# A change to a kernel

A Trainium2 kernel in raw Bass. Each change is traced through the code before it is run; then its result is given, and at the end why.

## The inputs

From the reference program:

~~~python
D_MODEL = 1024
BATCH = 1
SEQ = 256
DEPTH = 2
GRID_W = 64
CTX_LEN = 256
N_EVEN = (DEPTH + 1) // 2
N_ODD = DEPTH // 2
EPS = 1e-6
ROPE_HEAD_DIM = 64
ROPE_FREQS = ROPE_HEAD_DIM // 4
ROPE_BASE = 10000.0
SC_WIDTH = D_MODEL // 2
DA_HEADS = 4
DA_HEAD_DIM = ROPE_HEAD_DIM
DA_V_DIM = 2 * DA_HEAD_DIM
DA_QK_WIDTH = DA_HEADS * 2 * DA_HEAD_DIM
DA_WIDTH = DA_HEADS * DA_V_DIM
Q_BLOCK = 128
EVEN_SPLITS = (SC_WIDTH, 2 * SC_WIDTH, 3 * SC_WIDTH, 3 * SC_WIDTH + DA_QK_WIDTH, 3 * SC_WIDTH + 2 * DA_QK_WIDTH)
EVEN_IN = 3 * SC_WIDTH + 2 * DA_QK_WIDTH + DA_WIDTH
EVEN_OUT = SC_WIDTH + DA_WIDTH
POOL_WINDOWS = (2, 4, 8, 16)
POOL_RADII = tuple(w // 2 for w in POOL_WINDOWS)
POOL_GROUPS = 4
POOL_WIDTH = D_MODEL // 2
POOL_GROUP_DIM = POOL_WIDTH // POOL_GROUPS
RET_HEADS = 4
RET_QK_DIM = ROPE_HEAD_DIM
RET_V_DIM = 2 * RET_QK_DIM
RET_QK_WIDTH = RET_HEADS * RET_QK_DIM
RET_WIDTH = RET_HEADS * RET_V_DIM
RET_CHUNK = 128
ODD_OUT = POOL_WIDTH + RET_WIDTH
TOP_K = 4
def setup_inputs(seed=0):
    out = dict(first_inputs(seed))
    for name, value in second_inputs(seed + 1).items():
        if name != "x":
            out[name + "_2"] = value
    return out
def setup_inputs(seed=0):
    import zlib
    import numpy as np
    out = dict(_drawn_inputs(seed))
    spreads = {}
    factors = {'da_q_norm': 5.52,
     'da_k_norm': 4.811,
     'da_lq1': 7.666,
     'da_lk1': 8.0,
     'da_lq2': 6.449,
     'da_lk2': 8.0,
     'da_subln_g': 2.728,
     'pool_scale': 3.641,
     'ret_gn_g': 6.269,
     'ffn_conv_b': 8.0,
     'g_post_mix_2': 2.937,
     'attn_norm_w_2': 2.945,
     'hgrn_lb_2': 3.703,
     'hgrn_norm_w_2': 6.402,
     'g_post_ffn_2': 4.393,
     'b_router_2': 4.231,
     'b_gu_2': 8.0,
     'b_down_2': 8.0}
    for name, (base, spread) in spreads.items():
        noise = np.random.default_rng([zlib.crc32(name.encode()), seed]).standard_normal(out[name].shape)
        drawn = base * np.exp(spread * noise) if base else spread * noise
        out[name] = __import__('jax').numpy.asarray(drawn.astype(out[name].dtype))
    for name, factor in factors.items():
        out[name] = (out[name] * factor).astype(out[name].dtype)
    return out
~~~

## The kernel

This version passes the check below. Parts that the changes do not touch are left out, as marked.

~~~python
from contextlib import ExitStack
import numpy as np
import concourse.bass as bass
from concourse import mybir
ALU = mybir.AluOpType
ACT = mybir.ActivationFunctionType
AX = mybir.AxisListType
F32 = mybir.dt.float32
I32 = mybir.dt.int32
P = 128
D = 1024
DC = D // P
S = 256
T2 = 512
FFN = 2816
FC = FFN // P
EPS = 1e-6
LAM0 = 0.2
NE = 32
# ... lines 20 to 25 stand in the diff
VEC = [("cin", 16), ("c2", 8), ("mod_b0", 48), ("mod_b1", 48), ("mod_b2", 48),
       ("n1_0", 8), ("n2_0", 8), ("n1_1", 8), ("n2_1", 8), ("scw", 12), ("qg", 1), ("kg", 1),
       ("lq1", 1), ("lk1", 1), ("lq2", 1), ("lk2", 1), ("subln", 1),
       ("pscale", 4), ("decf", 4), ("decb", 4), ("gng", 1),
       ("fcw_0", 66), ("fcw_1", 66), ("fcb_0", 22), ("fcb_1", 22),
       ("gpm", 8), ("gqm", 8), ("anw", 4), ("hlb", 8), ("hnw", 4), ("gpf", 8), ("gqf", 8),
# ... lines 32 to 36 left out
def offsets(spec):
    at, out = 0, {}
# ... lines 39 to 42 left out
VOFF, NV = offsets(VEC)
TOFF, NT = offsets(TAB)
# ... lines 45 to 80 left out
def program(nc, xin, vec, tab, late, brouter, mod_w, ev_w_in, ev_w_out, od_w_in, od_w_out, pool_w,
            ffn_w_up, ffn_w_down, w_ada, w_in2, w_out2, w_router, w_gu, w_down, out):
    with ExitStack() as ctx:
        def sb(name, shape, dt=F32):
            return ctx.enter_context(nc.sbuf_tensor(name, shape, dt))
        def sem(name):
            return ctx.enter_context(nc.semaphore(name))
        wring = sb("wring", [P, RING, SLOT])
        xT = sb("xT", [P, DC, T2])
        hT = sb("hT", [P, DC, T2])
        big = sb("big", [P, 24, T2])
        tmp = sb("tmp", [P, 6, T2])
# ... lines 93 to 103 left out
        bank = [ctx.enter_context(nc.psum_tensor(f"bank{i}", [P, 512], F32)) for i in range(8)]
        def V(name, a=0, b=None):
            at, n = VOFF[name]
            return vecs[:, at + a:at + (n if b is None else b)]
        def V1(name, i=0):
            return V(name, i, i + 1)
        def C(name, a=0, b=None):
            at, n = TOFF[name]
# ... lines 112 to 127 left out
        bank_free = [sem(f"bank_free{i}") for i in range(8)]
        w_full = [sem(f"w_full{i}") for i in range(RING)]
        w_used = sem("w_used")
        names = {}
        def G(name):
            if name not in names:
                names[name] = sem(name)
            return names[name]
        turn = {}
# ... lines 137 to 142 stand in the diff
            return bank[b]
        def freed(eng, key):
            b, n = turn[key]
            eng.wait_ge(bank_free[b], n + 1)
        def release(ins, key):
            ins.then_inc(bank_free[turn[key][0]], 1)
        block = ctx.enter_context(nc.Block())
        def colsrc(w, c0, n=256, k0=0, k1=8):
            return (w[128 * k0:128 * k1, c0:c0 + n].rearrange("(k p) n -> p k n", p=P), (k1 - k0) * n)
        UNITS = [(h, qt) for h in range(4) for qt in range(4)]
        A2 = [(0, (0, 2, 4, 6)), (0, (1, 3, 5, 7)), (1, (0, 2)), (1, (1, 3)), (1, (4, 6)), (1, (5, 7))]
        NORM = [(0, 0, T2), (0, 3, T2), (1, 0, T2), (1, 3, S), (2, 0, S), (2, 3, S)]
# ... lines 155 to 213 left out
        gate = big[:, 13, 64:128].rearrange("p (t e) -> p t e", t=2)
# ... lines 215 to 218 left out
        cum = big[:, 13, 384:416]
        rt = big[:, 13, 416:512]
        le = big[:, 14, 0:NE]
        le2 = big[:, 14, NE:2 * NE]
        col = big[:, 14, 2 * NE:2 * NE + 3]
# ... lines 224 to 229 stand in the diff
                for j in range(2)}
        IN_NORM = {1: (1, 5), 2: (2, 0), 3: (2, 3), 4: (2, 4)}
        MOD_ORDER = [(m, part) for m in range(3) for part in range(6)]
        @block.tensor
        def _(pe):
            pending = [0]
            def mm(o, l, r, start, stop, inc=None):
                ins = pe.matmul(o, l, r, start=start, stop=stop, skip_group_check=True)
                if inc is not None:
                    ins.then_inc(inc, 1)
                elif pending[0]:
                    ins.then_inc(w_used, 1)
                    pending[0] -= 1
                return ins
            def claim(key, b=None):
                if b is None:
                    b = ringbank[0] % 4
                    ringbank[0] += 1
                turn[key] = (b, turns[b])
                if turns[b]:
                    pe.wait_ge(bank_free[b], turns[b])
# ... lines 251 to 260 stand in the diff
                bk, fl = claim(key)
                for i, s in enumerate(srcs):
                    waits(i)
                    last = i == len(srcs) - 1
                    mm(bk[:, 0:s.shape[-1]], mat, s, i == 0, last, fl if last else None)
            def norm(n):
                T = NORM[n][2]
                stat(("stat", n), ones, [hT[:, c, 0:T] for c in range(DC)],
                     lambda c: pe.wait_ge(G("x_squared"), DC * n + c + 1))
                if n in IN_NORM:
                    modulation(*IN_NORM[n])
            seen = [0]
            def hwait(n, c):
                if DC * n + c + 1 > seen[0]:
                    seen[0] = DC * n + c + 1
                    pe.wait_ge(G("h_ready"), seen[0])
            def modulation(m, part):
                w = (mod_w[0], mod_w[1], w_ada[0])[m].rearrange("(p t) n -> p t n", t=8)
                bk, fl = claim(("mr", m, part), 7)
                for s in range(4):
                    ws = slot((w[:, 2 * s:2 * s + 2, D * part:D * part + D], 2048)).rearrange("p (k n) -> p k n", k=2)
                    for k in range(2):
                        t = 2 * s + k
                        for g in range(4):
                            mm(bk[32 * g:32 * g + 32, 0:256], cs[:, t, :], ws[:, k, 256 * g:256 * g + 256],
                               t == 0, t == 7, fl if t == 7 and g == 3 else None)
                    done()
            def turn_rows(m, part):
                freed(pe, ("mr", m, part))
                bk, fl = claim(("mod", m, part), 6 if m == 0 else 7)
                for i in range(2):
                    ins = pe.transpose(bk[:, P * i:P * i + P], rows[:, part % 2, P * i:P * i + P], ident)
                ins.then_inc(fl, 1)
            def project(keys, src, n, T, wait=True, first=0, tok0=0):
                ws = slot(src).rearrange("p (k n) -> p k n", k=8)
                for cc, key in enumerate(keys):
                    bk, fl = claim(key)
                    for k in range(DC):
                        if wait:
                            hwait(n, k)
                        mm(bk[:, 0:T], ws[:, k, P * cc:P * cc + P], hT[:, k, tok0:tok0 + T],
                           k == 0, k == DC - 1, fl if k == DC - 1 else None)
                done()
            def project_rows(tag, w, c0, n, tiles, cols=range(2)):
                for s in cols:
                    ws = slot(colsrc(w, c0 + 256 * s)).rearrange("p (k n) -> p k n", k=8)
                    for tt in tiles:
                        bk, fl = claim((tag, s, tt))
                        for k in range(DC):
                            hwait(n, k)
# ... lines 311 to 317 stand in the diff
                    for g in range(ng):
                        k0, k1 = 8 * g, min(8 * g + 8, len(srcs))
                        ws = slot(colsrc(w, 256 * pair, 256, k0, k1)).rearrange("p (k n) -> p k n", n=256)
                        for cc in range(2):
                            for k in range(k0, k1):
                                if pair == 0 and cc == 0:
                                    waits(k)
# ... lines 325 to 330 stand in the diff
                norm(n)
                for jj in range(FC // 2):
                    project([("fa", l, 2 * jj + i) for i in range(2)], colsrc(ffn_w_up[l], 256 * jj), n, T)
                    project([("fb", l, 2 * jj + i) for i in range(2)], colsrc(ffn_w_up[l], FFN + 256 * jj), n, T)
                    if jj == 0:
# ... lines 336 to 341 stand in the diff
            modulation(0, 0)
            turn_rows(0, 0)
            modulation(0, 1)
            turn_rows(0, 1)
            bk, fl = claim("lam")
            pe.wait_ge(G("lam_prod"), 1)
            mm(bk[:, 0:2], ones[0:64, :], sm[0:64, 0:2], True, True, fl)
# ... lines 349 to 394 left out
            def fill(u, held):
                ws = held.rearrange("p (k n) -> p k n", k=8)
# ... lines 397 to 407 left out
            for u in range(len(UNITS) + 2):
                if u < len(UNITS):
                    scores(u)
                    if u == 0:
                        held = slot(colsrc(win, 2560 + 256))
                    elif u >= 4 and u % 2 == 0:
                        part, j = FILL[u]
                        held = slot(colsrc(win, 512 * part + P * j))
                    fill(u, held)
                    if u == 3 or (u >= 4 and u % 2):
                        done()
                if u in MOD_U:
                    modulation(1, MOD_U.index(u))
                if u - 1 in MOD_U:
                    turn_rows(1, MOD_U.index(u - 1))
                if 1 <= u <= len(UNITS):
                    turn_p(u - 1)
                if u >= 2:
# ... lines 426 to 434 stand in the diff
            turn_rows(*IN_NORM[2])
            project([("rq", 0), ("rq", 1)], colsrc(win, 512), 2, S)
            project_rows("v1", win, 1024, 2, range(4))
            for i in range(4):
                key = ("rk", i) if i < 2 else ("rq", i - 2)
                freed(pe, key)
                bk, fl = claim(("rrot", i))
                mm(bk[:, 0:S], rotm, RK[i][:, 0:S] if i < 2 else RQ[i - 2], True, True, fl)
# ... lines 443 to 476 left out
            ws = slot((pool_w[0].rearrange("g c d -> c g d"), 512))
# ... lines 478 to 515 left out
            def a_pv(pair):
# ... lines 517 to 520 left out
                for i in range(len(hs)):
                    for kt in range(qt + 1):
                        for u, (bk, fl) in zip(pair, bks):
                            h = A2[u][1][i]
                            q0 = 64 * (h % 2)
                            at = P * (i * (qt + 1) + kt)
                            last = i == len(hs) - 1 and kt == qt
# ... lines 528 to 590 left out
            contract("wo2", w_out2[0], CAT2, S, lambda k: pe.wait_ge(G("cat2"), k + 1))
# ... lines 592 to 605 left out
            for k in range(DC):
                s = k % 4
                hwait(5, k)
# ... lines 609 to 634 left out
            mm(bk[:, 0:2 * (MAXB + 1)], ones, diag, True, True, fl)
            pe.wait_ge(G("gates"), 1)
            bk, fl = claim("gt")
            for tt in range(2):
                mm(bk[0:NE, P * tt:P * tt + P], gate[:, tt, :], ident, tt == 0, tt == 1, fl if tt else None)
            freed(pe, ("bd", 1))
            freed(pe, "gt")
            for i in range(4):
                bk, fl = claim(("acc", i), i)
                for c in (2 * i, 2 * i + 1):
# ... lines 645 to 654 stand in the diff
                    ins.then_inc(inc, 1)
            def halves(bk, i):
                return bk[CAP * i:CAP * i + CAP, :]
            def kchunk(x, k):
                at = P * (k % 4) + CAP * (k // 4)
                return x[:, at:at + CAP]
            def gather(sels, inc):
                pe.wait_ge(G("m_sel"), sels)
                for tt in range(2):
                    for i in range(2):
                        last = tt == 1 and i == 1
                        xmm(halves(bank[7], i), SEL[:, tt, :], H2[:, tt, T2 * i:T2 * i + T2], tt == 0, tt == 1,
                            G("m_rows") if last else inc if (tt == 0 and i == 0) else None)
# ... lines 668 to 671 left out
            def bias():
# ... lines 673 to 675 left out
            def gate_up(ts, e, first=None):
                for t in ts:
                    ws = wslot(t, e)
# ... lines 679 to 687 left out
            def down(e):
                for s in range(4):
                    ws = wslot(GUC + s, e).rearrange("p (j n) -> p j n", j=2)
                    for j in range(2):
                        k = 2 * s + j
                        for i in range(2):
                            last = j == 1 and i == 1
# ... lines 695 to 703 left out
            for b in range(4, 8):
                pe.wait_ge(bank_free[b], turns[b])
# ... lines 706 to 756 left out
        def _(act):
            chain = [0]
            def link(ins):
                chain[0] += 1
                ins.then_inc(G("act_chain"), 1)
                act.wait_ge(G("act_chain"), chain[0])
            def A(o, i, f, **kw):
                return act.activation(o, i, f, **kw)
# ... lines 765 to 772 left out
            def norm_root(n, ready):
                m, part, T = NORM[n]
                if n in (0, 2, 4):
                    logs()
                for c in range(DC):
                    ready(c)
                    A(hT[:, c, 0:T], xT[:, c, 0:T], ACT.Square).then_inc(G("x_squared"), 1)
                rstd(("stat", n), tmp[:, 0, 0:T], D, T).then_inc(G("rstd"), 1)
            def norm_affine(n):
                m, part, T = NORM[n]
                act.wait_ge(G("gsc"), n + 1)
                for c in range(DC):
                    act.wait_ge(G("x_scaled"), DC * n + c + 1)
                    for hf in range(T // S):
                        ins = A(hT[:, c, S * hf:S * hf + S], hT[:, c, S * hf:S * hf + S], ACT.Identity,
                                scale=gsc[:, n, c, hf:hf + 1], bias=modv[:, m, 8 * part + c, hf:hf + 1])
                    ins.then_inc(G("h_ready"), 1)
                if n in IN_NORM:
                    take_rows(*IN_NORM[n])
            def norm(n, ready):
                norm_root(n, ready)
                norm_affine(n)
            def ffn(l, T):
                for j in range(FC):
                    bk = full(act, ("fa", l, j))
                    if j >= 4:
                        freed(act, ("fb", l, j - 4))
                    A(tmp[:, j % 4, 0:T], bk[:, 0:T], ACT.Identity, scale=V1(f"fcw_{l}", FC + j),
                      bias=V1(f"fcb_{l}", j)).then_inc(G("ffn_mid"), 1)
                    if j % 2:
# ... lines 803 to 808 stand in the diff
                if i >= 2:
                    full(act, ("mod", *MOD_ORDER[i - 2]))
                release(A(rows[:, part % 2, :], bk[:, 0:256], ACT.Copy), ("mr", m, part))
            act.dma_start(vecs[:, :], vec).then_inc(G("vecs_in"), 16)
            act.dma_start(tabs[:, :], tab).then_inc(G("tabs_in"), 16)
            act.wait_ge(G("vecs_in"), 16)
            act.wait_ge(G("cs_zero"), 1)
            A(cs[:, :, 0:2], V("cin").rearrange("p (t w) -> p t w", w=2), ACT.Silu)
            A(cs[:, :, 2], V("c2"), ACT.Silu).then_inc(G("cond"), 1)
# ... lines 818 to 827 left out
            def qk_rstd(c):
                if c >= 2:
                    act.wait_ge(G("qk_norm"), c - 1)
                rstd(("qks", c), tmp[:, 2 + c % 2, :], 64, T2).then_inc(G("qk_rstd"), 1)
# ... lines 832 to 846 left out
            def exps(u):
# ... lines 848 to 852 left out
                for m in range(2):
                    bk = full(act, ("s", u, m))
                    release(A(tmp[:, 2 * (u % 2) + m, 0:w], bk[:, 0:w], ACT.Exp, scale=0.125,
                              bias=sm[:, 8 + 8 * (u % 2) + m:9 + 8 * (u % 2) + m],
# ... lines 857 to 882 left out
                if u >= 2:
                    copy_o(u - 2)
            freed(act, ("o", len(UNITS) - 1))
            full(act, ("g", 0, 3))
            for h in range(4):
                A(hT[:, h, :], Oh(h), ACT.Square).then_inc(G("o_squared"), 1)
# ... lines 889 to 895 stand in the diff
            link(A(sm[:, 24:32], sm[:, 24:32], ACT.Copy, scale=-1.0))
            def decay(h):
                if h:
                    act.wait_ge(G("rd_done"), h)
                else:
                    act.wait_ge(G("dist"), 1)
                A(RD[h], DISTF, ACT.Exp, scale=sm[:, 24 + h:25 + h])
                A(EXPB, DISTB, ACT.Exp, scale=sm[:, 28 + h:29 + h]).then_inc(G("decays"), 1)
            decay(0)
            for i in range(2):
                bk = full(act, ("rk", i))
                release(A(RK[i], bk[:, :], ACT.Copy), ("rk", i))
# ... lines 908 to 956 left out
            for h in range(4):
# ... lines 958 to 961 left out
                A(CAT2[4 + h], CAT2[4 + h], ACT.Exp, scale=-1.0).then_inc(G("exp_b"), 1)
# ... lines 963 to 967 left out
            def a_exp(u):
# ... lines 969 to 972 left out
                for i in range(len(hs)):
                    ins = A(tmp[:, u % 4, w * i:w * i + w], tmp[:, u % 4, w * i:w * i + w], ACT.Exp,
                            bias=st[:, i:i + 1], accum_out=st[:, 4 + i:5 + i])
# ... lines 976 to 1043 left out
            norm(5, lambda c: act.wait_ge(G("x_mixed"), c + 1))
# ... lines 1045 to 1051 left out
            for tt in range(2):
                act.wait_ge(G("neg_top"), tt + 1)
                A(rt[:, 32 * tt:32 * tt + 32], lg[:, tt, :], ACT.Exp, bias=sm[:, 104 + tt:105 + tt]).then_inc(G("gate_exp"), 1)
# ... lines 1055 to 1057 left out
            def take_rows_x(n):
                act.wait_ge(G("m_rows"), n)
                A(XS, bank[7][:, :], ACT.Copy).then_inc(G("m_rows_out"), 1)
            def sig(n):
                act.wait_ge(G("m_glu_in"), n)
                A(SI, GL, ACT.Sigmoid, scale=1.702).then_inc(G("m_sig"), 1)
            def take_act(n):
                act.wait_ge(G("m_at"), n)
                A(AC, bank[6][:, :], ACT.Copy).then_inc(G("m_ac"), 1)
            def take_g(n):
                act.wait_ge(G("m_gt"), n)
                A(SGT, bank[7][:, 0:S], ACT.Copy).then_inc(G("m_sgt"), 1)
# ... lines 1070 to 1083 left out
            for c in range(DC):
                A(hT[:, c, 0:S], bank[c // 2][:, S * (c % 2):S * (c % 2) + S], ACT.Square).then_inc(G("fin_sq"), 1)
            act.wait_ge(G("fin_stat"), 1)
            link(A(tmp[:, 0, 0:S], bank[4][:, 0:S], ACT.Ln, scale=1.0 / D, bias=C("eps")))
            A(tmp[:, 0, 0:S], tmp[:, 0, 0:S], ACT.Exp, scale=-0.5).then_inc(G("fin_rstd"), 1)
        @block.vector
        def _(dve):
            chain = [0]
            v = dve
            def link(ins):
                chain[0] += 1
                ins.then_inc(G("dve_chain"), 1)
                dve.wait_ge(G("dve_chain"), chain[0])
            def TT(o, a, b, op):
                return v.tensor_tensor(o, a, b, op)
            def TS(o, a, s1, s2, op0, op1=None):
                return v.tensor_scalar(o, a, s1, s2, op0, op1) if op1 is not None else v.tensor_scalar(o, a, s1, None, op0)
            def STT(o, a, s1, b, op0, op1):
                return v.scalar_tensor_tensor(o, a, s1, b, op0, op1)
            MUL, ADD, SUB = ALU.mult, ALU.add, ALU.subtract
            def modulation(m, part):
                w = 2 if m < 2 else 1
                key = ("mod", m, part)
                bk = full(dve, key)
                mv = modv[:, m, 8 * part:8 * part + 8, :].rearrange("p (g i) w -> p g i w", i=2)
                bs = V(f"mod_b{m}", 8 * part, 8 * part + 8).rearrange("p (g i) -> p g i", i=2)
                tr = bk[:, 0:256].rearrange("p (i g w) -> p g i w", i=2, g=4)
                for x in range(w):
                    ins = TT(mv[:, :, :, x], tr[:, :, :, 2 if m == 2 else x], bs, ADD)
                release(ins, key)
                if part % 3 == 1:
                    freed(dve, key)
                    gain = (("n1_0", "n2_0"), ("n1_1", "n2_1"), ("gpm", "gpf"))[m][part // 3]
                    STT(gsc[:, 2 * m + part // 3, :, 0:w], modv[:, m, 8 * part:8 * part + 8, 0:w], 1.0,
                        V(gain).unsqueeze(2).to_broadcast([P, DC, w]), ADD, MUL).then_inc(G("gsc"), 1)
            def norm(n):
                T = NORM[n][2]
                dve.wait_ge(G("rstd"), n + 1)
                for c in range(DC):
                    TT(hT[:, c, 0:T], xT[:, c, 0:T], tmp[:, 0, 0:T], MUL).then_inc(G("x_scaled"), 1)
            def residual(tag, m, part, T):
                for c in range(DC):
                    bk = full(dve, (tag, c))
                    for hf in range(T // S):
                        ins = STT(xT[:, c, S * hf:S * hf + S], bk[:, S * hf:S * hf + S],
                                  modv[:, m, 8 * part + c, hf:hf + 1], xT[:, c, S * hf:S * hf + S], MUL, ADD)
                    release(ins, (tag, c))
            def seg(ap, T):
                return ap[:, 0:T].rearrange("p (g s) -> p g s", s=S)
            def ffn(l, T):
                for j in range(FC):
                    t = seg(tmp[:, j % 4, :], T)
                    bk = seg(full(dve, ("fa", l, j)), T)
                    dve.wait_ge(G("ffn_mid"), FC * l + j + 1)
                    link(STT(t[:, :, 1:S], bk[:, :, 0:S - 1], V1(f"fcw_{l}", j), t[:, :, 1:S], MUL, ADD))
                    release(STT(t[:, :, 0:S - 1], bk[:, :, 1:S], V1(f"fcw_{l}", 2 * FC + j), t[:, :, 0:S - 1],
                                MUL, ADD), ("fa", l, j))
                    if j % 2:
                        for i in (j - 1, j):
                            bk = full(dve, ("fb", l, i))
                            dve.wait_ge(G("ffn_silu"), FC * l + i + 1)
                            release(TT(big[:, i, 0:T], tmp[:, i % 4, 0:T], bk[:, 0:T], MUL), ("fb", l, i))
# ... lines 1146 to 1151 stand in the diff
            TT(sm[0:64, 1:2], V("lq2")[0:64], V("lk2")[0:64], MUL).then_inc(G("lam_prod"), 1)
            TT(sm[:, 32:36], V("hlb", 0, 4), V("hlb", 4, 8), SUB).then_inc(G("lb_diff"), 1)
            dve.wait_ge(G("tabs_in"), 16)
            norm(0)
            modulation(0, 0)
            modulation(0, 1)
            freed(dve, "lam")
            TS(sm[:, 4:5], sm[:, 2:3], sm[:, 3:4], LAM0, SUB, ADD).then_inc(G("lam"), 1)
            def qk_norm(c):
                dve.wait_ge(G("qk_rstd"), c + 1)
                STT(big[:, c, :], big[:, c, :], V("qg") if c < 4 else V("kg"), tmp[:, 2 + c % 2, :],
                    MUL, MUL).then_inc(G("qk_norm"), 1)
            def turn_pairs(x, t, key):
# ... lines 1165 to 1185 left out
            def att_p(u):
# ... lines 1187 to 1194 left out
                STT(e0, e0, sm[:, o + 4:o + 5], e1, MUL, SUB).then_inc(G("att_p"), 1)
            def conv_gates(part, j):
                cx, y = big[:, 20 + j, :], Yc(j)
                if part == 2:
# ... lines 1199 to 1203 left out
                    yy, cc = seg(y, T2), seg(cx, T2)
# ... lines 1205 to 1210 left out
            for u in range(len(UNITS) + 1):
# ... lines 1212 to 1217 left out
                if u - 1 in MOD_U:
                    modulation(1, MOD_U.index(u - 1))
            for h in range(4):
                dve.wait_ge(G("o_rstd"), h + 1)
                link(STT(Oh(h), Oh(h), V("subln"), tmp[:, h, :], MUL, MUL))
# ... lines 1223 to 1229 stand in the diff
                s_ = slice(S * kt, S * kt + S)
                TS(DISTF[:, s_], C("rbase"), -128.0 * kt, 0.0, ADD, ALU.max)
                TS(MASKF[:, s_], C("rbase"), -128.0 * kt, 0.0, ADD, ALU.is_ge)
                TS(MASKB[:, s_], C("rbase"), -128.0 * kt, 0.0, ADD, ALU.is_le)
                link(TS(DISTB[:, s_], C("rbase"), -1.0, 128.0 * kt, MUL, ADD))
                TS(DISTB[:, s_], DISTB[:, s_], 0.0, None, ALU.max)
                c_ = slice(T2 + S * kt, T2 + S * kt + S)
                TS(DISTF[:, c_], C("rbase"), 256.0 - 128.0 * kt, None, ADD)
                ins = TS(DISTB[:, c_], C("rbase"), -1.0, 256.0 + 128.0 * kt, MUL, ADD)
            ins.then_inc(G("dist"), 1)
            modulation(*IN_NORM[2])
            for h in range(4):
# ... lines 1242 to 1244 left out
                TT(RD[h], RD[h], EXPB, ADD).then_inc(G("rd_done"), 1)
# ... lines 1246 to 1259 left out
            for g, r in enumerate((1, 2, 4, 8)):
# ... lines 1261 to 1267 left out
                TT(RCAT[g], w_, RCAT[g], SUB).then_inc(G("pooled"), 1)
            for h in range(4):
                dve.wait_ge(G("ro_rstd"), h + 1)
                link(STT(RO[h], RO[h], V("gng"), RS[h], MUL, MUL))
                TT(RCAT[4 + h], RO[h], RG[h], MUL).then_inc(G("ro_normed"), 1)
# ... lines 1273 to 1279 left out
            TS(sm[:, 36:40], sm[:, 32:36], -1.0, 1.0, MUL, ADD).then_inc(G("lb_rest"), 1)
            norm(4)
            dve.wait_ge(G("lb_rest"), 1)
            for h in range(4):
                freed(dve, ("frg", h))
                TS(KD[h], KE[h], sm[:, 36 + h:37 + h], sm[:, 32 + h:33 + h], MUL, ADD).then_inc(G("forget"), 1)
# ... lines 1286 to 1290 left out
            for h in range(4):
# ... lines 1292 to 1294 left out
                TT(KD[h].rearrange("p (n c) -> p n c", c=HC), b3[:, :, HC - 1:HC].to_broadcast([P, S // HC, HC]), b3,
                   SUB).then_inc(G("scanned"), 1)
# ... lines 1297 to 1316 left out
            def a_p(u):
# ... lines 1318 to 1323 left out
                TT(t, t, st[:, 0:n].unsqueeze(2).to_broadcast([P, n, w]), MUL).then_inc(G("a_p"), 1)
# ... lines 1325 to 1366 left out
            TT(pgain, V("gqm"), modv[:, 2, 16:24, 0], MUL).then_inc(G("pgain"), 1)
# ... lines 1368 to 1371 left out
            for h in range(4):
# ... lines 1373 to 1375 left out
                TT(CAT2[4 + h], OR[h], GR[h], MUL).then_inc(G("cat2"), 1)
            dve.wait_ge(G("post_rstd"), 1)
            for c in range(DC):
                link(TT(Y2[c], Y2[c], tmp[:, 0, 0:S], MUL))
                TT(xT[:, c, 0:S], xT[:, c, 0:S], Y2[c], ADD).then_inc(G("x_mixed"), 1)
# ... lines 1381 to 1428 left out
            for tt in range(2):
                dve.wait_ge(G("gate_exp"), tt + 1)
                link(v.tensor_tensor_reduce(out=gate[:, tt, :], in0=rt[:, 32 * tt:32 * tt + 32], in1=msk[:, tt, :],
                                            scale=1.0, scalar=0.0, op0=MUL, op1=ADD,
# ... lines 1433 to 1458 left out
            def take_x(n):
                dve.wait_ge(G("m_x"), n)
                v.tensor_copy(XG, bank[7][:, :]).then_inc(G("m_xg"), 1)
            def activate(n):
                dve.wait_ge(G("m_glu"), n)
                TS(GL, bank[4][:, :], 7.0, None, ALU.min).then_inc(G("m_glu_in"), 1)
                dve.wait_ge(G("m_lin"), n)
                TS(LI, bank[5][:, :], 7.0, -7.0, ALU.min, ALU.max).then_inc(G("m_lin_in"), 1)
                dve.wait_ge(G("m_glu_in"), n)
                dve.wait_ge(G("m_lin_in"), n)
                STT(LI, LI, 1.0, GL, ADD, MUL).then_inc(G("m_prod"), 1)
                dve.wait_ge(G("m_prod"), n)
                dve.wait_ge(G("m_sig"), n)
                TT(AV, LI, SI, MUL).then_inc(G("m_act"), 1)
            def take_y(n):
                dve.wait_ge(G("m_y"), n)
                v.tensor_copy(YK, bank[6][:, :]).then_inc(G("m_yk"), 1)
# ... lines 1476 to 1496 left out
            TT(fgain, V("gqf"), modv[:, 2, 40:48, 0], MUL)
# ... lines 1498 to 1502 left out
            for c in range(DC):
                link(STT(YF[c], bank[c // 2][:, S * (c % 2):S * (c % 2) + S], fgain[:, c:c + 1], tmp[:, 0, 0:S], MUL, MUL))
                TT(xT[:, c, 0:S], xT[:, c, 0:S], YF[c], ADD).then_inc(G("x_final"), 1)
        @block.sync
        def _(sp):
# ... lines 1508 to 1526 stand in the diff
                c = sp.value_load(itab[0:1, 1, bass.ds(e - 1, 1)], min_val=0, max_val=MAXB - 2)
                for s in range(RING):
                    sp.wait_ge(G("moe_used"), c * RING + (s + 1))
                    src = (w_gu[0, bass.ds(e, 1), P * s:P * s + P, :].rearrange("a p n -> p (a n)") if s < GUC else
                           w_down[0, bass.ds(e, 1), 256 * (s - GUC):256 * (s - GUC) + 256, :].rearrange(
                               "a (j p) n -> p j (a n)", p=P))
                    load(n0 + s, src, SLOT)
            for c in range(DC):
                sp.wait_ge(G("x_final"), c + 1)
                sp.dma_start(out[P * c:P * c + P, :], xT[:, c, 0:S]).then_inc(G("stored"), 16)
            sp.wait_ge(G("stored"), 16 * DC)
def columns(a):
    return np.asarray(a).reshape(-1, P).T
def kernel(**inputs):
# ... lines 1541 to 1564 left out
    tab, late = tables()
# ... lines 1566 to 1573 left out
    args = [nc.dram_tensor("in_" + n, a.shape, mybir.dt.from_np(a.dtype), kind="ExternalInput").ap()
            for n, a in arrays.items()]
    args.append(nc.dram_tensor("out_x", (D, S), F32, kind="ExternalOutput").ap())
# ... lines 1577 to 1579 left out
~~~

## The check

Each version is built for the chip and then run in the instruction-level simulator with its race detector on. The run must end, and the outputs must be finite and agree with the reference within bounds. A version can fail by a data race, a semaphore race, a deadlock, NaN or inf, wrong values, a read of memory that it has not written, or a refusal by the build. The simulator fills memory that was never written with NaN and refuses most reads of bytes that still belong to an earlier tile. The race detector takes semaphore waits and drains, with what follows from them, as order. Queue order serves between TensorE's matmuls and transposes, except in the row-tile case below; on another engine it does not order a compute instruction's write after an earlier compute instruction's read, whatever the distance. It also counts as data races, when nothing orders them, two engines on one PSUM bank and 32-partition quadrant, reads included; two matmuls from different row tiles of one tiling mode into one bank and quadrant; and two Pool instructions in which different Q7 cores both read or both write the same 16 partitions, the cores being counted from each operand's start partition. A wait on an engine's compute instruction covers its earlier compute instructions. Most reads of SBUF or PSUM bytes last written under another tensor's name are refused, padding included.

## Change 1, to the kernel above

~~~diff
--- before.py
+++ after.py
@@ -20,6 +20,7 @@
 CAP = 64
 MAXB = S * 4 // CAP + NE
 RING = 12
+NARROW = 7
 SLOT = 2048
 GUC = 8
 HC = 32
@@ -137,6 +138,15 @@
         turns = [0] * 8
         ringbank = [0]
         stream = []
+        places = []
+        ring_now = [RING]
+        ring_use = [[0, -1] for _ in range(RING)]
+        def place():
+            i = min(range(ring_now[0]), key=lambda i: ring_use[i][1])
+            uses, last = ring_use[i]
+            ring_use[i] = [uses + 1, len(places)]
+            places.append((i, uses, last))
+            return i, uses
         def full(eng, key):
             b, n = turn[key]
             eng.wait_ge(bank_full[b], n + 1)
@@ -224,6 +234,24 @@
         diag = big[:, 15, 0:2 * (MAXB + 1)]
         LP = GL[:, 0:S]
         pgain = sm[:, 112:120]
+        NPAIR = FC
+        HSUM = [wring[:, NARROW + i // 2, 1024 * (i % 2):1024 * (i % 2) + 1024].rearrange("p (k s) -> p k s", k=4)
+                for i in range(4)]
+        WSUM = [wring[:, NARROW + 2 + i, :].rearrange("p (t k n) -> p t k n", t=4, k=4) for i in range(2)]
+        PART = [[wring[:, NARROW + 4, 768 * i + S * x:768 * i + S * x + S] for x in range(3)] for i in range(2)]
+        COUT = [tmp[:, 4:6, :], big[:, 22:24, :]]
+        PRODUCTS = {}
+        order = 0
+        for i in range(NPAIR + 1):
+            for name in ("first", "b22", "t2", "t1", "b21", "t3", "t4"):
+                who = i - 1 if name == "b22" else i
+                if 0 <= who < NPAIR:
+                    order += 1
+                    PRODUCTS[who, name] = order
+        def pair_banks(i):
+            a, b = bank[2 * (i % 3)], bank[2 * (i % 3) + 1]
+            return a[:, 0:S], a[:, S:T2], b[:, 0:S], b[:, S:T2]
+        PAIR_SLOT = {}
         MOE = {}
         MOD_U = (3, 5, 9, 13, 15)
         FILL = {4 + 6 * pr + 2 * i + j: (part, 2 * pr + j) for pr in range(2) for i, part in enumerate((1, 2, 0))
@@ -251,10 +279,10 @@
                 turns[b] += 1
                 return bank[b], bank_full[b]
             def slot(src):
-                n = len(stream)
                 stream.append(src)
-                pe.wait_ge(w_full[n % RING], 16 * (n // RING + 1))
-                return wring[:, n % RING, :]
+                i, uses = place()
+                pe.wait_ge(w_full[i], 16 * (uses + 1))
+                return wring[:, i, :]
             def done():
                 pending[0] += 1
             def stat(key, mat, srcs, waits):
@@ -311,7 +339,7 @@
                             mm(bk[:, 0:256], hT[:, k, P * tt:P * tt + P], ws[:, k, :],
                                k == 0, k == DC - 1, fl if k == DC - 1 else None)
                     done()
-            def contract(tag, w, srcs, T, waits):
+            def contract(tag, w, srcs, T, waits, behind=None):
                 ng = (len(srcs) + 7) // 8
                 for pair in range(4):
                     b2 = [claim((tag, 2 * pair + cc)) for cc in range(2)]
@@ -325,6 +353,8 @@
                                 last = k == len(srcs) - 1
                                 mm(b2[cc][0][:, 0:T], ws[:, k - k0, P * cc:P * cc + P], srcs[k],
                                    k == 0, last, b2[cc][1] if last else None)
+                                if behind and pair == 0 and cc == 0 and k == 3:
+                                    behind()
                         done()
             def ffn(l, T):
                 n = 1 + 2 * l
@@ -336,6 +366,65 @@
                         turn_rows(*IN_NORM[n])
                 contract(("dn", l), ffn_w_down[l], [big[:, j, 0:T] for j in range(FC)], T,
                          lambda j: freed(pe, ("fb", l, j)))
+            def ffn_seven():
+                norm(1)
+                for b in range(6):
+                    if turns[b]:
+                        pe.wait_ge(bank_free[b], turns[b])
+                own = {}
+                def product(i, name, o, mats, movs, start=False):
+                    for k in range(4):
+                        mm(o, mats[k], movs[k], start and k == 0, k == 3, G("st_prod") if k == 3 else None)
+                def weights(ws, kh, nh):
+                    return [ws[:, 4 * kh + k, P * nh:P * nh + P] for k in range(4)]
+                def sums(i, t):
+                    return [WSUM[i % 2][:, t, k, :] for k in range(4)]
+                def moving(kh, th):
+                    return [hT[:, 4 * kh + k, S * th:S * th + S] for k in range(4)]
+                def hsum(x):
+                    return [HSUM[x][:, k, :] for k in range(4)]
+                def last_product(i):
+                    pe.wait_ge(G("st_c22"), i + 1)
+                    product(i, "b22", pair_banks(i)[2], weights(own[i], 1, 1), hsum(3))
+                    done()
+                for i in range(NPAIR):
+                    x0, x1, y0, y1 = pair_banks(i)
+                    PAIR_SLOT[i] = len(stream)
+                    own[i] = slot(colsrc(ffn_w_up[0], FFN * (i % 2) + 256 * (i // 2))).rearrange("p (k n) -> p k n", k=8)
+                    if i >= 3:
+                        pe.wait_ge(G("st_out"), i - 2)
+                        pe.wait_ge(G("st_c11"), i - 2)
+                    if i == 0:
+                        for k in range(4):
+                            hwait(1, k)
+                    product(i, "first", x0, weights(own[i], 0, 0), moving(0, 0), True)
+                    if i:
+                        last_product(i - 1)
+                    if i == 0:
+                        for k in range(4, 8):
+                            hwait(1, k)
+                        pe.wait_ge(G("st_hsum"), 1)
+                    pe.wait_ge(G("st_wsum"), i + 1)
+                    product(i, "t2", x1, sums(i, 1), hsum(1))
+                    product(i, "t1", y0, sums(i, 0), hsum(0), True)
+                    pe.wait_ge(G("st_p1"), i + 1)
+                    product(i, "b21", x0, weights(own[i], 1, 0), moving(1, 0))
+                    pe.wait_ge(G("st_u2"), i + 1)
+                    if i == 0:
+                        pe.wait_ge(G("st_hsum"), 3)
+                    product(i, "t3", x1, sums(i, 2), hsum(2))
+                    product(i, "t4", y1, sums(i, 3), moving(1, 1))
+                    if i == 1:
+                        turn_rows(*IN_NORM[1])
+                ring_now[0] = RING
+                PAIR_SLOT["back"] = len(places) - 1
+                for i in range(NARROW, RING):
+                    ring_use[i][1] = PAIR_SLOT["back"]
+                ringbank[0] += (2 - ringbank[0]) % 4
+                pe.wait_ge(G("st_out"), NPAIR - 2)
+                pe.wait_ge(G("st_c11"), NPAIR - 2)
+                contract(("dn", 0), ffn_w_down[0], [big[:, j, :] for j in range(FC)], T2,
+                         lambda j: pe.wait_ge(G("st_act"), j + 1), lambda: last_product(NPAIR - 1))
             pe.wait_ge(G("tabs_in"), 16)
             norm(0)
             pe.wait_ge(G("cond"), 1)
@@ -426,9 +515,11 @@
                     pv(u - 2)
             for h in range(4):
                 stat(("os", h), ones, [hT[:, h, :]], lambda i: pe.wait_ge(G("o_squared"), h + 1))
+            ring_now[0] = NARROW
+            PAIR_SLOT["free"] = max(ring_use[i][1] for i in range(NARROW, RING)) + 1
             contract("wo0", ev_w_out[0], [Yc(j) for j in range(4)] + [Oh(h) for h in range(4)], T2,
                      lambda k: freed(pe, ("g", 0, k)) if k < 4 else pe.wait_ge(G("o_normed"), k - 3))
-            ffn(0, T2)
+            ffn_seven()
             norm(2)
             win = od_w_in[0]
             project([("rk", 0), ("rk", 1)], colsrc(win, 768), 2, T2)
@@ -645,10 +736,12 @@
                     mm(bk[:, S * (c % 2):S * (c % 2) + S], BD[:, P * c:P * c + P], GT, c % 2 == 0, True)
             base = len(stream)
             MOE["slot0"] = base
+            for s in range(RING):
+                place()
             def wslot(s, e):
-                n = base + s
-                pe.wait_ge(w_full[n % RING], e * 16 + 16 * (n // RING + 1))
-                return wring[:, n % RING, :]
+                i, uses, last = places[base + s]
+                pe.wait_ge(w_full[i], e * 16 + 16 * (uses + 1))
+                return wring[:, i, :]
             def xmm(o, l, r, start, stop, inc=None):
                 ins = pe.matmul(o, l, r, start=start, stop=stop, skip_group_check=True)
                 if inc is not None:
@@ -803,6 +896,35 @@
                         for i in (j - 1, j):
                             freed(act, ("fa", l, i))
                             A(tmp[:, i % 4, 0:T], tmp[:, i % 4, 0:T], ACT.Silu).then_inc(G("ffn_silu"), 1)
+            def ffn_seven():
+                for i in range(NPAIR + 1):
+                    if i < NPAIR:
+                        act.wait_ge(G("st_prod"), PRODUCTS[i, "first"])
+                        if i >= 2:
+                            act.wait_ge(G("st_c22"), i - 1)
+                        A(PART[i % 2][0], pair_banks(i)[0], ACT.Copy).then_inc(G("st_p1"), 1)
+                    jj = (i - 1) // 2
+                    if i % 2:
+                        act.wait_ge(G("st_out"), i)
+                        act.wait_ge(G("st_c11"), i)
+                        for c in range(2):
+                            j = 2 * jj + c
+                            if j >= 4:
+                                act.wait_ge(G("st_act"), j - 3)
+                            A(tmp[:, j % 4, :], COUT[0][:, c, :], ACT.Identity, scale=V1("fcw_0", FC + j),
+                              bias=V1("fcb_0", j)).then_inc(G("ffn_mid"), 1)
+                    if i < NPAIR:
+                        act.wait_ge(G("st_prod"), PRODUCTS[i, "b21"])
+                        if i >= 2:
+                            if i % 2:
+                                act.wait_ge(G("st_act"), 2 * jj)
+                            else:
+                                act.wait_ge(G("st_conv"), i // 2)
+                        A(COUT[i % 2][:, 0, 0:S], pair_banks(i)[0], ACT.Copy).then_inc(G("st_c11"), 1)
+                    if i % 2:
+                        act.wait_ge(G("st_conv"), jj + 1)
+                        for j in (2 * jj, 2 * jj + 1):
+                            A(tmp[:, j % 4, :], tmp[:, j % 4, :], ACT.Silu).then_inc(G("ffn_silu"), 1)
             def take_rows(m, part):
                 bk = full(act, ("mr", m, part))
                 i = MOD_ORDER.index((m, part))
@@ -889,7 +1011,7 @@
             for h in range(4):
                 rstd(("os", h), tmp[:, h, :], P, T2).then_inc(G("o_rstd"), 1)
             norm(1, lambda c: freed(act, ("wo0", c)))
-            ffn(0, T2)
+            ffn_seven()
             norm(2, lambda c: freed(act, (("dn", 0), c)))
             act.dma_start(xT[:, 2:DC, S:T2], late.rearrange("p (k s) -> p k s", s=S)).then_inc(G("late_loaded"), 16)
             link(A(sm[:, 24:32], vecs[:, VOFF["decf"][0]:VOFF["decf"][0] + 8], ACT.Exp))
@@ -1146,6 +1268,78 @@
                     if j == 1:
                         modulation(*IN_NORM[1 + 2 * l])
                 residual(("dn", l), l, 5, T)
+            def ffn_seven():
+                def weight_sums(i):
+                    at, uses, last = places[PAIR_SLOT[i]]
+                    ws = wring[:, at, :].rearrange("p (k n) -> p k n", k=8)
+                    b11, b12, b21, b22 = ws[:, 0:4, 0:P], ws[:, 0:4, P:], ws[:, 4:8, 0:P], ws[:, 4:8, P:]
+                    t1, t2, t3, t4 = (WSUM[i % 2][:, t] for t in range(4))
+                    dve.wait_ge(w_full[at], 16 * (uses + 1))
+                    if i >= 2:
+                        dve.wait_ge(G("st_prod"), PRODUCTS[i - 2, "t4"])
+                    link(TT(t1, b12, b11, SUB))
+                    link(TT(t2, b22, t1, SUB))
+                    TT(t3, b22, b12, SUB)
+                    TT(t4, t2, b21, SUB).then_inc(G("st_wsum"), 1)
+                def hidden_sums():
+                    for k in range(4):
+                        dve.wait_ge(G("h_ready"), DC + 5 + k)
+                        link(TT(HSUM[0][:, k, :], hT[:, k, S:T2], hT[:, 4 + k, S:T2], ADD))
+                        ins = TT(HSUM[1][:, k, :], HSUM[0][:, k, :], hT[:, k, 0:S], SUB)
+                    ins.then_inc(G("st_hsum"), 1)
+                    TT(HSUM[2], hT[:, 0:4, 0:S], hT[:, 0:4, S:T2], SUB).then_inc(G("st_hsum"), 1)
+                    dve.wait_ge(G("st_hsum"), 1)
+                    TT(HSUM[3], hT[:, 4:8, 0:S], HSUM[1], SUB).then_inc(G("st_hsum"), 1)
+                def u2(i):
+                    p1, q2, q3 = PART[i % 2]
+                    dve.wait_ge(G("st_p1"), i + 1)
+                    dve.wait_ge(G("st_prod"), PRODUCTS[i, "t2"])
+                    TT(q2, pair_banks(i)[1], p1, ADD).then_inc(G("st_u2"), 1)
+                def lower(i):
+                    x0, x1, y0, y1 = pair_banks(i)
+                    p1, q2, q3 = PART[i % 2]
+                    dve.wait_ge(G("st_prod"), PRODUCTS[i, "t3"])
+                    link(TT(q3, x1, p1, ADD))
+                    TT(COUT[i % 2][:, 1, S:T2], y0, q3, ADD).then_inc(G("st_c22"), 1)
+                    dve.wait_ge(G("st_prod"), PRODUCTS[i, "t4"])
+                    TT(COUT[i % 2][:, 0, S:T2], q3, y1, SUB)
+                def upper(i):
+                    dve.wait_ge(G("st_prod"), PRODUCTS[i, "b22"])
+                    TT(COUT[i % 2][:, 1, 0:S], pair_banks(i)[2], PART[i % 2][1], ADD).then_inc(G("st_out"), 1)
+                def convolve(jj):
+                    for c in range(2):
+                        j = 2 * jj + c
+                        t, co = seg(tmp[:, j % 4, :], T2), seg(COUT[0][:, c, :], T2)
+                        dve.wait_ge(G("ffn_mid"), j + 1)
+                        link(STT(t[:, :, 1:S], co[:, :, 0:S - 1], V1("fcw_0", j), t[:, :, 1:S], MUL, ADD))
+                        ins = STT(t[:, :, 0:S - 1], co[:, :, 1:S], V1("fcw_0", 2 * FC + j), t[:, :, 0:S - 1], MUL, ADD)
+                    ins.then_inc(G("st_conv"), 1)
+                def gate(jj):
+                    dve.wait_ge(G("st_out"), 2 * jj + 2)
+                    dve.wait_ge(G("st_c11"), 2 * jj + 2)
+                    for c in range(2):
+                        j = 2 * jj + c
+                        dve.wait_ge(G("ffn_silu"), j + 1)
+                        TT(big[:, j, :], tmp[:, j % 4, :], COUT[1][:, c, :], MUL).then_inc(G("st_act"), 1)
+                dve.wait_ge(w_used, PAIR_SLOT["free"])
+                weight_sums(0)
+                hidden_sums()
+                for i in range(NPAIR):
+                    if i + 1 < NPAIR:
+                        weight_sums(i + 1)
+                    if i:
+                        upper(i - 1)
+                        if i % 2 == 0:
+                            gate(i // 2 - 1)
+                    u2(i)
+                    if i % 2:
+                        convolve(i // 2)
+                    lower(i)
+                    if i == 2:
+                        modulation(*IN_NORM[1])
+                upper(NPAIR - 1)
+                gate(NPAIR // 2 - 1)
+                residual(("dn", 0), 0, 5, T2)
             v.memset(cs[:, :, :], 0.0).then_inc(G("cs_zero"), 1)
             dve.wait_ge(G("vecs_in"), 16)
             TT(sm[0:64, 0:1], V("lq1")[0:64], V("lk1")[0:64], MUL)
@@ -1223,7 +1417,7 @@
                 TS(Oh(h), Oh(h), 1.0 - LAM0, None, MUL).then_inc(G("o_normed"), 1)
             residual("wo0", 0, 2, T2)
             norm(1)
-            ffn(0, T2)
+            ffn_seven()
             norm(2)
             dve.wait_ge(G("x_scaled"), 3 * DC)
             for kt in range(2):
@@ -1508,19 +1702,26 @@
             sp.dma_start(xT[:, :, :], xin).then_inc(G("x_loaded"), 16)
             n0 = MOE["slot0"]
             def load(n, src, w):
-                sp.dma_start(wring[:, n % RING, 0:w] if len(src.shape) == 2 else
-                             wring[:, n % RING, 0:w].rearrange("p (k n) -> p k n", k=src.shape[1]),
-                             src).then_inc(w_full[n % RING], 16)
+                i = places[n][0]
+                sp.dma_start(wring[:, i, 0:w] if len(src.shape) == 2 else
+                             wring[:, i, 0:w].rearrange("p (k n) -> p k n", k=src.shape[1]),
+                             src).then_inc(w_full[i], 16)
+            def wait_free(n):
+                i, uses, last = places[n]
+                if last >= 0:
+                    sp.wait_ge(w_used, min(last + 1, n))
+                if last == PAIR_SLOT["back"]:
+                    sp.wait_ge(G("st_prod"), PRODUCTS[NPAIR - 1, "b22"])
+                    sp.wait_ge(G("st_out"), NPAIR)
             for n, (src, w) in enumerate(stream):
-                if n >= RING:
-                    sp.wait_ge(w_used, n - RING + 1)
+                wait_free(n)
                 load(n, src, w)
             def expert(s, e):
                 if s < GUC:
                     return w_gu[0, e, P * s:P * s + P, :]
                 return w_down[0, e, 256 * (s - GUC):256 * (s - GUC) + 256, :].rearrange("(j p) n -> p j n", p=P)
             for s in range(RING):
-                sp.wait_ge(w_used, n0 + s - RING + 1)
+                wait_free(n0 + s)
                 load(n0 + s, expert(s, 0), SLOT)
             sp.wait_ge(G("tables"), 1)
             with sp.Fori(1, NE) as e:
~~~

### Trace

1. The hunks in order.
- Constants: `NARROW = 7`.
- Ring placement: `place()` picks the least recently used slot and records `(i, uses, last)`.
- Layout: `HSUM`, `WSUM` and `PART` in wring slots 7 to 11, `COUT` in `tmp[:, 4:6]` and `big[:, 22:24]`, the `PRODUCTS` numbering, `pair_banks` on banks 0 to 5.
- `slot`, `wslot`, `load` and `wait_free`: indices move from `n % RING` to places.
- `contract`: gains `behind`.
- PE `ffn_seven`: seven products per weight slot, semaphore `st_prod`.
- PE caller: ring narrowed before `wo0`, `ffn_seven` called.
- ACT `ffn_seven`: `PART` copies, `COUT` C11 copies, conv centre tap, Silu.
- DVE `ffn_seven`: weight sums, hidden sums, U2, lower, upper, conv, gate.
- SP: the waits for a free slot.

2. Is the algebra right? With A the tokens by K matrix, `HSUM[0]` is A21+A22, `HSUM[1]` subtracts A11, `HSUM[2]` is A11-A21 and `HSUM[3]` is A12-`HSUM[1]`. The weight sums are t1=B12-B11, t2=B22-t1, t3=B22-B12 and t4=t2-B21. These are the Winograd sums. x0 becomes P1 then P1+P2, which is C11. x1 is P6 then P6+P7. y0 is P5, then P5+P3. y1 is P4. `q2` is U2, `q3` is U3, and the four outputs are U7=y0+q3, U6=q3-y1, U5=y0+U2 and C11. The values come out right if each read falls at its intended time.

3. Are the accumulate flags right? Only `first` (x0) and `t1` (y0) have `start` True. The Trainium skill's PSUM page says that the first-matmul flag clears bits over the whole 2 KiB bank on the written quadrants, so x1 finds clear bits after `first`, and y1 after `t1`. Thus `t2` and `t4` overwrite at k=0 and add afterwards. `b21`, `t3` and `b22` add on set bits. The `first` of i+1 goes to another bank pair, so it leaves the y0 bits of i alone before `b22`.

4. Is `PRODUCTS` in the PE's order? For i=0: first=1, t2=2, t1=3, b21=4, t3=5, t4=6. For i=1: first=7, b22 of 0 =8, t2=9, t1=10, b21=11, t3=12, t4=13. The PE issues `first`, `last_product(i-1)`, t2, t1, b21, t3, t4, which matches. The last b22 follows inside `contract` through `behind()`, after t4 of i=21. The numbering holds.

5. Do the waits end? On trip 0 the DVE needs slot loads 0 and 1 and `h_ready`, and the PE needs `st_wsum` 1 and `st_hsum` 1. ACT needs `st_prod` 1 for the copy and 4 for C11. `u2(0)` needs `st_p1` 1 and `st_prod` 2. `lower(0)` needs 5 and then 6, and the PE's t3 needs `st_u2` 1, which comes earlier. On trip 1, ACT waits `st_out` 1, that is `upper(0)`, which needs product 8, which needs `st_c22` 1 from `lower(0)`. DVE `convolve(0)` waits `ffn_mid`, given by ACT after `st_out` 1 and `st_c11` 1. ACT's Silu waits `st_conv` 1. `gate(0)` runs on trip 2 after `upper(1)`. No cycle appears in these trips. On trip 21 ACT still runs C11, and the i=22 pass only closes ACT's loop. Seven slots hold the two open weight tiles with room to load.

6. Now the PSUM banks. `pair_banks` returns `a[:, 0:S], a[:, S:T2], b[:, 0:S], b[:, S:T2]`. Each `bank{i}` is `[P, 512]` F32, 2 KiB, exactly one bank, so x0 and x1 share one bank, and y0 and y1 share another. All products write 128 partitions, so all four quadrants are touched. The PSUM page states that two engines on one bank and quadrant collide whether or not their columns are disjoint, reads included, and the check counts that as a data race.

7. Trip 0, bank 0. The PE finishes `first` (`st_prod` 1) and ACT then runs `A(PART[i % 2][0], pair_banks(i)[0], ACT.Copy)`, reading bank 0 columns 0 to 255. What does the PE wait on before t2, which writes bank 0 columns 256 to 511? It waits for `hwait(1, 4..7)`, `st_hsum` 1 and `st_wsum` 1. The `pe.wait_ge(G("st_p1"), i + 1)` stands after t2 and t1, in front of b21 only.

8. Could one of those waits imply the copy's completion by another path? `st_wsum` 1 comes from `weight_sums(0)` and `st_hsum` from `hidden_sums`, both ahead of `u2(0)`, which is the DVE's first wait on `st_p1`. `h_ready` is set by ACT in `norm(1, ...)`, before ACT enters `ffn_seven`, so it covers only earlier ACT work. On a middle trip, i=5, `last_product(4)` waits `st_c22` 5 from `lower(4)`, behind `u2(4)`, which covers `st_p1` 5 but not 6. `st_wsum` 6 is from `weight_sums(5)`, issued in DVE trip 4. So nothing orders ACT's read of bank a for trip i against t2's write to that bank on any trip.

9. Does the same fault stand elsewhere? After t2, `TT(q2, pair_banks(i)[1], p1, ADD)` has the DVE read bank a. The PE's b21 writes bank a after waiting only for `st_p1`; the `st_u2` wait comes after b21. These are unordered too. After b21, ACT's C11 copy reads bank a while t3 writes it: t3 waits for `st_u2` but not `st_c11`. That copy also meets the DVE's `TT(q3, x1, p1, ADD)` with no wait between them.

10. Bank b as well: `lower` reads y0 after `t3` is counted, while the PE's t4 writes y1 with no further wait. Then `TT(COUT[i % 2][:, 0, S:T2], q3, y1, SUB)` reads y1 after `st_c22` has been raised, and b22, released by that same `st_c22`, writes y0 in that bank. Several pairs of this kind occur on each trip.

11. Could the build refuse first? `TT(q2, ...)`, `TT(q3, ...)` and the others each take at most one PSUM input, as the page on PSUM demands of VectorE. Matmul outputs are 256 columns inside one bank. The `WSUM`, `HSUM` and `PART` views end within 2048 elements: PART's last is 768+768=1536. `PAIR_SLOT` and `places` are filled in the tensor block, which is traced ahead of the vector and sync blocks. No refusal shows.

12. Remaining places, briefly. `wait_free` takes `last + 1` on `w_used`. For the freed upper slots it adds the b22 and `st_out` 22 waits, which cover the reads of HSUM, WSUM and PART. The DVE's first write to slots 7 to 11 sits behind `dve.wait_ge(w_used, PAIR_SLOT["free"])`. `wslot` and the expert loads use 12 distinct slots, since the least recently used choice cycles over all twelve. These close.

13. Weighing: the unordered pairs of steps 7 to 10 stand from the first trip and lack an ordering wait on every schedule. No deadlock or refusal was found ahead of them. The forecast is a data race, met first between ACT's `PART` copy of x0 and the PE's `t2` matmul into the other half of the same bank.

Verdict before the run: it fails with a data race (chance of passing: 5 in 100).

### Result

The version failed with a data race.

~~~text
PsumBankConflict: PSUM bank conflict (core 0): PE WRITE(bank0) and the earlier Activation READ(bank0) both use PSUM bank 0, partitions 0-31, and nothing orders them: the earlier instruction is Activation instruction #192 and engine PE is only synchronized with Activation instructions through #190.
Prior Instruction I-4994 : ACT Activation wait:S[st_prod]>=1 out=[dt.float32@wring_set+22528:[[24576, 128], [1, 256]]] in=[dt.float32@bank0_set:[[512, 128], [1, 256]], 0, 1, 0] func=ActivationFunctionType.Copy  update:S[st_p1]++1
Current Instruction I-1248 :  PE Matmult wait:S[st_wsum]>=1 out=[dt.float32@bank0_set+256:[[512, 128], [1, 256]]] in=[dt.float32@wring_set+15360:[[24576, 128], [1, 256]], dt.float32@wring_set+18944:[[24576, 128], [1, 128]]] start_tensor_calc=False stop_tensor_calc=False tile_size=(128, 128) tile_position=(0, 0) 
~~~

## Trying a fix

Steps 6 and 7 found it: I-4994, ACT #192, copies x0 of trip 0 from `bank0_set` columns 0-255, while PE's I-1248, t2, writes columns 256-511 after `st_wsum` only. Steps 9 and 10 name its siblings. Separate banks cure all without serializing products.

~~~diff
--- before.py
+++ after.py
@@ -250,6 +250,6 @@
                     PRODUCTS[who, name] = order
         def pair_banks(i):
-            a, b = bank[2 * (i % 3)], bank[2 * (i % 3) + 1]
-            return a[:, 0:S], a[:, S:T2], b[:, 0:S], b[:, S:T2]
+            b = 2 - 2 * (i % 2)
+            return tuple(bank[j][:, 0:S] for j in (b, 4, b + 1, 5))
         PAIR_SLOT = {}
         MOE = {}
@@ -392,7 +392,7 @@
                     PAIR_SLOT[i] = len(stream)
                     own[i] = slot(colsrc(ffn_w_up[0], FFN * (i % 2) + 256 * (i // 2))).rearrange("p (k n) -> p k n", k=8)
-                    if i >= 3:
-                        pe.wait_ge(G("st_out"), i - 2)
-                        pe.wait_ge(G("st_c11"), i - 2)
+                    if i >= 2:
+                        pe.wait_ge(G("st_out"), i - 1)
+                        pe.wait_ge(G("st_c11"), i - 1)
                     if i == 0:
                         for k in range(4):
@@ -406,5 +406,5 @@
                         pe.wait_ge(G("st_hsum"), 1)
                     pe.wait_ge(G("st_wsum"), i + 1)
-                    product(i, "t2", x1, sums(i, 1), hsum(1))
+                    product(i, "t2", x1, sums(i, 1), hsum(1), True)
                     product(i, "t1", y0, sums(i, 0), hsum(0), True)
                     pe.wait_ge(G("st_p1"), i + 1)
@@ -414,5 +414,5 @@
                         pe.wait_ge(G("st_hsum"), 3)
                     product(i, "t3", x1, sums(i, 2), hsum(2))
-                    product(i, "t4", y1, sums(i, 3), moving(1, 1))
+                    product(i, "t4", y1, sums(i, 3), moving(1, 1), True)
                     if i == 1:
                         turn_rows(*IN_NORM[1])
@@ -422,6 +422,6 @@
                     ring_use[i][1] = PAIR_SLOT["back"]
                 ringbank[0] += (2 - ringbank[0]) % 4
-                pe.wait_ge(G("st_out"), NPAIR - 2)
-                pe.wait_ge(G("st_c11"), NPAIR - 2)
+                pe.wait_ge(G("st_out"), NPAIR - 1)
+                pe.wait_ge(G("st_c11"), NPAIR - 1)
                 contract(("dn", 0), ffn_w_down[0], [big[:, j, :] for j in range(FC)], T2,
                          lambda j: pe.wait_ge(G("st_act"), j + 1), lambda: last_product(NPAIR - 1))
~~~

Six banks still suffice: x0 and y0 alternate between pairs, x1 stays in bank 4 and y1 in bank 5. `st_c22` guards t2's reuse, `st_u2` guards t4's, and the raised counts guard x0 and y0. Own start flags replace the shared bit clearing. The last pair ends in banks 0 and 1, so `contract` still starts at 2. The tighter waits show no cycle; a fault in left-out uses of `tmp` or `big` remains the main risk. Chance of passing: 82 in 100.

The patched version passed the check.

The pass confirms that the bank layout, two added start flags and raised counts together satisfy the check; no hunk was run alone, and the patched version was not run on a chip. It cures the fault. The explicit waits in front of `first` now name the last reads of the previous-but-one pair; before, they named those of the pair ahead of that one. The cause's "after `st_wsum` only" is false: the PE had also waited for `h_ready` and `st_hsum`. No other place to mend shows.

## Why change 1 failed

The deciding rule is on the Trainium skill's PSUM page and in the check: two engines may not use one bank and quadrant unordered, disjoint columns and reads included. Before the change, `claim` gave each of the feed-forward outputs a whole bank, guarded by `bank_full` and `bank_free`.

On a chip the results would be harmed when the accesses overlap. The page measured a TensorE write against a ScalarE read at disjoint columns: `PSUM_COLLISION`, with mostly wrong data in the reader.

The trace in hindsight. The forecast was right. Steps 7 and 8 decided it: they name the pair that the run reported and show that none of the waits ahead of `t2` implies the end of that copy.

The further pairs of steps 9 and 10 (`u2` against `b21`, the C11 copy against `t3` and against the `q3` read, `y0` against `t4`, `y1` against `b22`) were not shown separately by a run. They follow from the same lines. The patched version has none of them, since the four outputs of a pair now lie in different banks. Both runs bear out step 11: the build accepts the program. The verdict did not rest on left-out lines.

To carry over. When a change packs two matmul outputs into column halves of one PSUM bank, check every two accesses by different engines to that bank on the same 32-partition quadrant, two reads included: a wait, or what follows from one, must order them, whichever half each touches. Disjoint columns give no protection; different quadrants do.
